# A change to a kernel

A Trainium2 kernel in raw Bass. Each change is traced through the code before it is run; then its result is given, and at the end why.

## The inputs

From the reference program:

~~~python
D_MODEL = 1024
BATCH = 1
SEQ = 512
DEPTH = 1
GRID_W = 64
CTX_LEN = 256
RMS_EPS = 1e-6
D_MIX = 2 * D_MODEL
HEAD_DIM = 64
SSD_WIDTH = D_MIX // 2
SSD_HEADS = SSD_WIDTH // HEAD_DIM
SSD_GROUPS = 4
SSD_HPG = SSD_HEADS // SSD_GROUPS
SSD_STATE = 128
SSD_CONV = 5
SSD_CHUNK = 128
SSD_CONV_DIM = SSD_WIDTH + 2 * SSD_GROUPS * SSD_STATE
HY_WIDTH = D_MIX - SSD_WIDTH
HY_HEADS = HY_WIDTH // HEAD_DIM
HY_ORDER = 2
HY_SHORT = 3
HY_EMB = 33
HY_BANDS = (HY_EMB - 1) // 2
HY_HIDDEN = 64
HY_TARGET = 1e-2
HY_FAST_DECAY = 0.3
HY_SLOW_DECAY = 1.5
HY_MAX_DECAY = math.log(HY_TARGET) / HY_FAST_DECAY
HY_MIN_DECAY = math.log(HY_TARGET) / HY_SLOW_DECAY
PEER_HEADS = 8
PEER_KEYS = 128
PEER_EXPERTS = PEER_KEYS * PEER_KEYS
PEER_TOPK = 16
PEER_DKEY = 256
PEER_BLOCK = 128
OFF_XBC = SSD_WIDTH
OFF_DT = OFF_XBC + SSD_CONV_DIM
OFF_HY = OFF_DT + 2 * SSD_HEADS
D_IN_PROJ = OFF_HY + (HY_ORDER + 1) * HY_WIDTH
DEPTH_2 = 2
N_EVEN = (DEPTH_2 + 1) // 2
N_ODD = DEPTH_2 // 2
def setup_inputs(seed=0):
    out = dict(first_inputs(seed))
    for name, value in second_inputs(seed + 1).items():
        if name != "x":
            out[name + "_2"] = value
    return out
def setup_inputs(seed=0):
    import zlib
    import numpy as np
    out = dict(_drawn_inputs(seed))
    spreads = {}
    factors = {'ssd_d': 2.803}
    for name, (base, spread) in spreads.items():
        noise = np.random.default_rng([zlib.crc32(name.encode()), seed]).standard_normal(out[name].shape)
        drawn = base * np.exp(spread * noise) if base else spread * noise
        out[name] = jnp.asarray(drawn.astype(out[name].dtype))
    for name, factor in factors.items():
        out[name] = (out[name] * factor).astype(out[name].dtype)
    return out
~~~

## The kernel

This version passes the check below. Parts that the changes do not touch are left out, as marked.

~~~python
import concourse.bass as bass
from concourse import mybir
# ... lines 3 to 8 stand in the diff
AX = mybir.AxisListType
class Queues:
    def __init__(self, nc, ctx):
        self.nc, self.ctx = nc, ctx
# ... lines 13 to 15 left out
        self.pend = {e: {} for e in self.q}
        for e in ("tensor", "vector", "scalar", "gpsimd"):
            self.sem(e)
    def sem(self, name):
        if name not in self.sems:
            self.sems[name] = self.ctx.enter_context(self.nc.semaphore("s_" + name))
            self.count[name] = 0
        return self.sems[name]
    def _waits(self, eng, deps):
        want = dict(self.pend[eng])
        self.pend[eng] = {}
# ... lines 27 to 35 left out
        for s, v in want.items():
            if v > self.seen[eng].get(s, 0):
                self.seen[eng][s] = v
                self.q[eng].append(("w", self.sems[s], v))
    def op(self, eng, fn, deps, inc=True):
# ... lines 41 to 45 left out
        self.q[eng].append(("o", fn, self.sems[eng], 1))
# ... lines 47 to 53 left out
    def P(self, fn, *deps, inc=True):
        return self.op("tensor", fn, deps, inc)
    def D(self, out, in_, name, *deps, eng="sync"):
        self.sem(name)
        self._waits(eng, deps)
        self.count[name] += 16
        self.q[eng].append(("o", lambda e: e.dma_start(out, in_), self.sems[name], 16))
        return (name, self.count[name])
    def barrier(self, *engines):
        for e in engines or ("tensor", "vector", "scalar", "gpsimd"):
            for s in ("tensor", "vector", "scalar", "gpsimd"):
                if self.count[s]:
                    self.pend[e][s] = self.count[s]
    def emit(self):
# ... lines 68 to 77 left out
        block.vector(lambda e: run(e, self.q["vector"]))
# ... lines 79 to 85 stand in the diff
    ("sinf", 2), ("hy_fb", 16), ("hy_norm", 8), ("norm2", 8), ("final_norm", 8), ("ln_g", 48), ("ln_b", 48),
# ... lines 87 to 93 left out
    at, out = 0, {}
# ... lines 95 to 99 left out
CST, NCST = layout(CST_COLS)
# ... lines 101 to 113 left out
class Program:
    def __init__(self, nc, T, stages, dumps=None):
        self.nc, self.T, self.stages, self.dumps = nc, T, stages, dumps
# ... lines 117 to 127 stand in the diff
        at, m = CST[name]
        return self.v(self.cst0 + at + k, m if n is None else n)
    def bank(self):
        b = self.nb
        self.nb = (self.nb + 1) % 8
        assert not self.busy[b], "bank in use"
        self.busy[b] = True
        return b
# ... lines 136 to 164 stand in the diff
        if op1 is None:
# ... lines 166 to 169 left out
    def cp(self, out, a, *deps, eng="vector"):
        return self.Q.op(eng, lambda e: e.tensor_copy(out, a), deps)
    def act(self, out, a, f, *deps, bias=0.0, scale=1.0):
        return self.Q.A(lambda e: e.activation(out, a, f, bias=bias, scale=scale), *deps)
# ... lines 174 to 179 left out
    def dump(self, name, ap, *deps):
        if self.dumps is not None:
            self.Q.barrier("gpsimd")
            o = self.nc.dram_tensor("dump_" + name, tuple(ap.shape), F32, kind="ExternalOutput").ap()
            t = self.Q.D(o, ap, "dump", deps, eng="gpsimd")
            for e in ("vector", "scalar", "tensor", "sync"):
                self.Q.pend[e]["dump"] = t[1]
            self.outtok = t
            self.dumps.append("dump_" + name)
    def begin(self):
# ... lines 190 to 213 stand in the diff
        t = self.ts(out, self.PS[b][:, 0:n], scale, ALU.mult, eps, ALU.add, deps)
# ... lines 215 to 217 left out
    def sumsq(self, srcs, n, sq, lhs, deps):
        b = self.bank()
        used = [None, None]
        for k, s in enumerate(srcs):
            q = self.v(sq + 512 * (k % 2), n)
# ... lines 223 to 229 stand in the diff
            b = self.bank()
            for k in range(nt):
                t = self.mm(self.PS[b][:, 0:n], ones, srcs[k], k == 0, k == nt - 1, deps[k], self.free[b])
            nd = [self.stt(dsts[k], self.PS[b][:, 0:n], -1.0 / (128 * nt), srcs[k], ALU.mult, ALU.add, t) for k in range(nt)]
            self.done(b, nd[-1])
            srcs, deps = dsts, nd
        b, t = self.sumsq(srcs, n, wk, ones, deps)
        r = self.v(wk + 1024, n)
        t = self.rstd(b, n, 1.0 / (128 * nt), eps, r, t)
        out = []
        for k in range(nt):
# ... lines 241 to 246 stand in the diff
        t = self.act(e, x, ACT.Abs, deps)
# ... lines 248 to 259 left out
    def modulation(self):
        sc = self.al(16)
# ... lines 262 to 271 stand in the diff
        self.done(b, t)
        for i, (a, nm) in enumerate(((8, "norm1"), (56, "norm1"), (32, "norm2"))):
            self.stt(self.v(self.COL + 8 * i, 8), self.v(self.MOD + a, 8), 1.0, self.prm(nm, 0, 8), ALU.add, ALU.mult, t)
        self.Q.barrier()
    def col(self, i, k):
        return self.v(self.COL + 8 * i + k, 1)
    def mod(self, m, k):
# ... lines 279 to 290 stand in the diff
        WDT = self.al(256)
        XNC = WKB
        xc = CHB
# ... lines 294 to 310 stand in the diff
                t = self.mm(PS[b][:, 32 * tt:32 * tt + 32], xnt(k, tt), self.v(WDT + 32 * k, 32), k == 0, k == 7, tw, self.free[b])
# ... lines 312 to 317 left out
        ta = self.act(self.v(S1, 32), self.prm("a_log", 0, 32), ACT.Exp, t)
        ta = self.ts(self.v(S1, 32), self.v(S1, 32), -1.0, ALU.mult, None, None, ta)
# ... lines 320 to 339 left out
        for o in range(16):
            ctx_too = o < 12
# ... lines 342 to 348 stand in the diff
            self.done(bs[0], t)
# ... lines 350 to 372 left out
        self.Q.barrier()
# ... lines 374 to 382 left out
        for d, order in ((0, (4, 5, 0, 1, 2)), (1, (5, 4, 3, 2, 1))):
# ... lines 384 to 413 left out
        self.Q.barrier("gpsimd", "vector")
# ... lines 415 to 420 left out
        self.Q.barrier()
# ... lines 422 to 425 left out
        for o in range(8):
# ... lines 427 to 470 left out
            ty = self.stt(y, y, self.prm("ssd_d", o), PS[by][:, :], ALU.mult, ALU.add, ty)
# ... lines 472 to 484 stand in the diff
                y = self.v(CHX + 512 * o, 512)
# ... lines 486 to 491 left out
            for o in (2 * g, 2 * g + 1):
                y = self.v(CHX + 512 * o, 512)
                t1 = self.stt(y, y, self.prm("ssd_norm", o), r, ALU.mult, ALU.mult, t)
# ... lines 495 to 502 stand in the diff
# ... lines 503 to 512 left out
    def shortconv(self, o, dst, wk, wst, deps=()):
        i = self.sc
        self.sc = (self.sc + 1) % 2
        b = self.bank()
        tok = self.group([self.PS[b][:, :]], [self.xn], 8, self.free[b])
        p = wk + 514 * i
        t = self.act(self.v(p + 1, 512), self.PS[b][:, :], ACT.Copy, tok, wst[i])
        self.done(b, t)
        t = self.ts(dst, self.v(p, 512), self.prm("hy_sw", o), ALU.mult, self.prm("hy_sb", o), ALU.add, t, deps)
        for j in (1, 2):
            t = self.stt(dst, self.v(p + j, 512), self.prm("hy_sw", 24 * j + o), dst, ALU.mult, ALU.add, t)
        wst[i] = t
        return t
    def sine(self, x, k, f, *deps):
# ... lines 527 to 529 left out
        for part in (6.28125, 0.0019350051879882812, 3.0199159819567e-07):
# ... lines 531 to 551 stand in the diff
        h = self.A[0:64, H2:H2 + 512]
# ... lines 553 to 555 left out
        for i, (w, r) in enumerate(((self.A[0:33, W12:W12 + 64], self.A[0:33, ZP:ZP + 512]),
# ... lines 557 to 560 left out
# ... lines 561 to 575 stand in the diff
            for half in range(2):
                self.Q.barrier("scalar")
# ... lines 578 to 599 left out
                for f in range(4):
# ... lines 601 to 621 left out
# ... lines 622 to 628 stand in the diff
                            tm = self.mm(PS[b][:, :], self.v(YF + 2048 * j + 512 * f + 128 * cc, 128),
                                         self.v(TB + 4096 + 2048 * j + 512 * f, 512), f == 0 and j == 0, f == 3 and j == 1, t4, self.free[b])
# ... lines 631 to 640 stand in the diff
                t = self.cp(hp.rearrange("p (r w) -> p r w", r=8), h.rearrange("p (w r) -> p r w", r=8), wkw)
                th = self.cp(h, hp, t, wh)
                wkw = [wkw, th]
                self.Q.barrier("tensor")
# ... lines 645 to 647 left out
        SQ, R = HF, HF + 1024
        self.Q.barrier()
        self.Q.barrier("sync")
        wr = [None, None]
        for o in range(8):
            vv = self.v(VC + 512 * o, 512)
            r = self.v(R + 512 * (o % 2), 512)
            b, t = self.sumsq([vv], 512, SQ, self.cst("bd64"), tv[o])
            t = self.rstd(b, 512, 1.0 / 64, 1e-6, r, t, wr[o % 2])
# ... lines 657 to 665 stand in the diff
        self.dump("h1", self.v(self.HX, 4096))
        self.top = self.base
    def totok4(self, SRC, DST, o, t):
        b = self.bank()
        for c in range(4):
            t1 = self.tr(self.PS[b][:, 128 * c:128 * c + 128], self.v(SRC + 512 * o + 128 * c, 128), t, self.free[b])
        d3 = self.v(DST, 4096).rearrange("p (c x) -> p c x", c=4)
        self.ut = self.cp(d3[:, :, 128 * o:128 * o + 128], self.PS[b][:, :].rearrange("p (c x) -> p c x", c=4), t1)
        self.done(b, self.ut)
# ... lines 675 to 691 stand in the diff
            tok = self.group([PS[b][:, :]], [hn], 8, nt, self.free[b])
# ... lines 693 to 695 left out
        Q.barrier("vector")
# ... lines 697 to 701 left out
        for tt in range(4):
# ... lines 703 to 758 left out
        Q.barrier()
        Q.barrier("sync")
        self.dump("et", self.v(ET, 1536))
        self.top = mark
# ... lines 763 to 765 left out
        wab, wst, tgw = [None] * 16, [None, None], []
        for t0 in range(0, 512, 4):
# ... lines 768 to 780 left out
            if t0 % 64 == 60:
# ... lines 782 to 815 stand in the diff
                    else:
                        t = self.tt(o, o, PS[b][:, :], ALU.add, tok, to[m])
                    if p == 0 and m == 0:
                        to = [None] * 8
                    to[m] = t
                    self.done(b, t)
                wv[p % 2] = tok
# ... lines 823 to 837 stand in the diff
            b = self.bank()
            tok = self.group([self.PS[b][:, :]], [src], K, deps, self.free[b])
            t = self.stt(self.H(o), self.PS[b][:, :], factor / self.ALPHA, self.H(o), ALU.mult, ALU.add, tok)
# ... lines 841 to 870 stand in the diff
        t = self.ts(dst, self.v(p, 512), self.prm(w, o), ALU.mult, self.prm(bias, o), ALU.add, t, deps)
        for j in (1, 2, 3):
            t = self.stt(dst, self.v(p + j, 512), self.prm(w, nw * j + o), dst, ALU.mult, ALU.add, t)
        wst[i] = t
# ... lines 875 to 880 stand in the diff
        tw = Q.D(self.v(RGW, 1024), T["rgw"], "rgw", eng="sync")
        tw2 = Q.D(self.v(WIF, 64), T["w_if"], "rgw", eng="sync")
        mark = self.top
        U, R, I_, GX = self.al(2048), self.al(2048), self.al(2048), self.al(2048)
        self.sc = 0
        z = [self.ms(self.v(PW + 515 * i, 3), 0.0) for i in range(2)]
        wst = [z, z]
# ... lines 888 to 891 left out
        tu = [self.conv4(self.v(U + 512 * o, 512), PW, wst, "rg_cw", 4, o, "rg_cb") for o in range(4)]
# ... lines 893 to 899 stand in the diff
        for g, dst, bias in ((0, R, "rg_ba"), (1, I_, "rg_bx")):
# ... lines 901 to 922 left out
        Q.barrier()
        self.top = mark
        QK, VT, SO, G4, GBC, EM = self.al(4096), self.al(2048), self.al(2048), self.al(4096), self.al(1024), self.al(1024)
        DW = self.al(2048)
        BC = SM + 16
# ... lines 928 to 957 left out
# ... lines 958 to 964 stand in the diff
            for c in range(4):
                t1 = self.tr(PS[b][:, 128 * c:128 * c + 128], self.v(VC + 512 * o + 128 * c, 128), t, self.free[b])
            tv = self.cp(self.v(VT, 2048).rearrange("p (c x) -> p c x", c=4)[:, :, 128 * o:128 * o + 128],
                         PS[b][:, :].rearrange("p (c x) -> p c x", c=4), t1)
# ... lines 969 to 975 stand in the diff
        wgb, wem, wdw, n = [None, None], [None, None], [tv] * 4, 0
        ty = []
        for h in range(4):
# ... lines 979 to 988 left out
            for j in range(4):
                N = 512 - 128 * j
# ... lines 991 to 1015 left out
            ty.append(t)
# ... lines 1017 to 1024 stand in the diff
        wr = [after, after]
# ... lines 1026 to 1039 left out
    def shifted(self, o, dst, wk, wst, mu):
# ... lines 1041 to 1047 stand in the diff
        t = self.tt(dst, self.v(p, 512), self.v(p + 1, 512), ALU.subtract, t)
        t = self.stt(dst, dst, mu, self.v(p + 1, 512), ALU.mult, ALU.add, t)
        wst[i] = t
        return t
    def tok4(self, src, dst, nt, o, deps, eng="vector"):
# ... lines 1053 to 1060 left out
    def odd(self):
        Q, PS, T = self.Q, self.PS, self.T
        YM = self.al(4096)
        WK, PW, PC = self.al(1536), self.al(1026), self.al(32)
# ... lines 1065 to 1067 left out
        R, K, KK = self.al(2048), self.al(2048), self.al(2048)
        AR, AT, BT, KT, VT = self.al(4096), self.al(2048), self.al(2048), self.al(2048), self.al(2048)
        mark = self.top
        V, LW, AV, CU = self.al(2048), self.al(2048), self.al(2048), self.al(2048)
        E1 = YM
# ... lines 1073 to 1078 stand in the diff
            t3.append(self.shifted(o, self.v(d, 512), PW, wst, self.prm("rk_mu", o)))
# ... lines 1080 to 1097 left out
        wr = [None, None]
# ... lines 1099 to 1133 left out
        for c in range(4):
# ... lines 1135 to 1141 left out
                         PS[b][:, :].rearrange("p (c x) -> p c x", c=4), ACT.Copy, t)
# ... lines 1143 to 1149 stand in the diff
            buf = bufs[sl]
            MQ, NQ, XT, X, Z, L, AU = (buf + a for a in (0, 1024, 2048, 2560, 3072, 3584, 4096))
# ... lines 1152 to 1248 left out
        Q.barrier()
        S = bufs[0]
# ... lines 1251 to 1263 left out
        ty = []
# ... lines 1265 to 1281 left out
            self.done(b, t1)
# ... lines 1283 to 1288 stand in the diff
        tw = Q.D(self.A[0:16, GB:GB + 256], T["gla_gB"], "gla", eng="scalar")
# ... lines 1290 to 1292 left out
        for at, n, f in proj:
# ... lines 1294 to 1300 stand in the diff
# ... lines 1301 to 1364 left out
        ty = []
# ... lines 1366 to 1379 left out
# ... lines 1380 to 1387 stand in the diff
    p = Program(nc, T, stages, dumps)
    with p.ctx:
# ... lines 1390 to 1394 left out
        if "inj" in T:
# ... lines 1396 to 1414 stand in the diff
        p.Q._waits("sync", [t])
        p.Q.emit()
def blocks(w):
    K, N = w.shape
    a = w.reshape(K // 128, 128, N // 128, 128).transpose(2, 0, 1, 3)
    return units(a.reshape(-1, 128, 128))
# ... lines 1421 to 1444 left out
        parts = [c, s, c.T / 512, s.T / 512]
        dft.append(np.concatenate([x.reshape(4, 128, 512).transpose(1, 0, 2).reshape(128, 2048) for x in parts], 1))
# ... lines 1447 to 1454 left out
def lay_out(I):
    I = {k: np.asarray(v) for k, v in I.items()}
# ... lines 1457 to 1459 left out
    P = {
        "c": cols(I["c"]), "cctx": cols(I["c_ctx"]), "b_mod": cols(I["b_mod"]), "norm1": cols(I["norm1"]),
        "ssd_cw": cols(I["ssd_conv_w"]), "ssd_cb": cols(I["ssd_conv_b"]), "a_log": row(I["ssd_a_log"]),
        "dt_bias": row(I["ssd_dt_bias"]), "ssd_d": cols(np.repeat(I["ssd_d"].reshape(-1), 64)),
        "ssd_norm": cols(I["ssd_norm"]), "hy_sw": cols(I["hy_short_w"]), "hy_sb": cols(I["hy_short_b"]),
        "hy_b1": pad(I["hy_b1"]), "hy_b2": pad(I["hy_b2"]),
# ... lines 1466 to 1476 left out
    prm = np.concatenate([P[n] for n, _ in PRM_COLS], 1)
# ... lines 1478 to 1480 left out
# ... lines 1481 to 1487 stand in the diff
# ... lines 1488 to 1519 left out
    T = {n: nc.dram_tensor(f"in_{n}", a.shape, F32, kind="ExternalInput").ap() for n, a in arrays.items()}
# ... lines 1521 to 1524 left out
~~~

## The check

Each version is built for the chip and then run in the instruction-level simulator with its race detector on. The run must end, and the outputs must be finite and agree with the reference within bounds. A version can fail by a data race, a semaphore race, a deadlock, NaN or inf, wrong values, a read of memory that it has not written, or a refusal by the build. The simulator fills memory that was never written with NaN and refuses most reads of bytes that still belong to an earlier tile.

## Change 1, to the kernel above

~~~diff
--- before.py
+++ after.py
@@ -3,6 +3,7 @@
 from contextlib import ExitStack
 import numpy as np
 F32 = mybir.dt.float32
+F32R = mybir.dt.float32r
 U32 = mybir.dt.uint32
 ALU = mybir.AluOpType
 ACT = mybir.ActivationFunctionType
@@ -79,7 +80,8 @@
         block.scalar(lambda e: run(e, self.q["scalar"]))
         block.gpsimd(lambda e: run(e, self.q["gpsimd"]))
         block.sync(lambda e: run(e, self.q["sync"]))
-RING = 6
+RS, RW = 3, 3
+RAW = ("w_mod",)
 PRM_COLS = [
     ("c", 8), ("cctx", 8), ("b_mod", 48), ("norm1", 8), ("ssd_cw", 80), ("ssd_cb", 16), ("a_log", 32),
     ("dt_bias", 32), ("ssd_d", 8), ("ssd_norm", 8), ("hy_sw", 72), ("hy_sb", 24), ("hy_b1", 1), ("hy_b2", 1),
@@ -117,11 +119,19 @@
         self.ctx = ExitStack()
     def al(self, n):
         at = self.top
-        self.top += n
+        self.top += (n + 7) // 8 * 8
         assert self.top <= self.size, (self.top, self.size)
         return at
     def v(self, at, n):
         return self.A[:, at:at + n]
+    def window(self, at, n):
+        if (at, n) not in self.windows:
+            self.windows[at, n] = self.nc.alloc_sbuf_tensor_at(f"R{at}_{n}", [128, n], F32R, offset=self.at0 + 4 * at)
+        self.live = [w for w in self.live if w[0] + w[1] <= at or w[0] >= at + n] + [(at, n)]
+        return self.windows[at, n][:, :]
+    def vr(self, at, n):
+        a, m = next(w for w in self.live if w[0] <= at and at + n <= w[0] + w[1])
+        return self.windows[a, m][:, at - a:at - a + n]
     def prm(self, name, k=0, n=1):
         return self.v(self.prm0 + PRM[name][0] + k, n)
     def cst(self, name, k=0, n=None):
@@ -136,29 +146,53 @@
     def done(self, b, *toks):
         self.busy[b] = False
         self.free[b] = list(toks)
-    def blk(self):
-        u, j = divmod(self.cur, 8)
-        self.cur += 1
-        return self.v(self.ring0 + 1024 * (u % RING) + 128 * j, 128), self.loaded[u], u, j == 7
-    def load_unit(self, u, *deps):
+    def load_unit(self, u):
         if u < len(self.units):
             name, i = self.units[u]
-            s = u % RING
-            self.loaded[u] = self.Q.D(self.v(self.ring0 + 1024 * s, 1024), self.T[name][i], f"ring{s}", *deps)
+            s = u % RS
+            self.loaded[u] = self.Q.D(self.v(self.st0 + 1024 * s, 1024), self.T[name][i], f"st{s}", self.st_free.get(u - RS))
+    def split_units(self, upto):
+        while self.next_split <= upto and self.next_split in self.loaded:
+            u = self.next_split
+            self.next_split += 1
+            if self.units[u][0] in RAW:
+                continue
+            st, wr = self.st0 + 1024 * (u % RS), self.wr0 + 2048 * (u % RW)
+            t = self.split(self.v(st, 1024), wr, wr + 1024, 1024, self.loaded[u], self.wr_free.get(u - RW))
+            self.splitted[u] = t
+            self.st_free[u] = t
+            self.load_unit(u + RS)
+    def split(self, src, hi, lo, n, *deps, hi_eng="scalar", lo_eng="vector"):
+        h, l = self.window(hi, n), self.window(lo, n)
+        hv = h.bitcast(F32)
+        t = self.act(h, src, ACT.Copy, deps) if hi_eng == "scalar" else self.cp(h, src, deps, eng=hi_eng)
+        return self.tt(l, src, hv, ALU.subtract, t, eng=lo_eng)
+    def released(self, u, tok):
+        self.wr_free[u] = tok
+        if self.units[u][0] in RAW:
+            self.st_free[u] = tok
+            self.load_unit(u + RS)
+        self.split_units(u + RW)
     def mm(self, out, lhsT, rhs, start, stop, *deps, inc=None):
         return self.Q.P(lambda e: e.matmul(out, lhsT, rhs, start=start, stop=stop), *deps,
                         inc=stop if inc is None else inc)
     def group(self, outs, rhss, K, *deps):
         tok = None
         for k in range(K):
-            w, loaded, u, last = self.blk()
+            u, j = divmod(self.cur, 8)
+            self.cur += 1
+            at = self.wr0 + 2048 * (u % RW) + 128 * j
+            hi, lo = self.vr(at, 128), self.vr(at + 1024, 128)
             for i, (o, r) in enumerate(zip(outs, rhss)):
-                fin = i == len(outs) - 1
-                tok = self.mm(o, w, r(k), k == 0, k == K - 1, loaded, deps,
-                              inc=fin and (k == K - 1 or last))
-            if last:
-                self.load_unit(u + RING, tok)
+                xh, xl = r(k)
+                self.mm(o, hi, xh, k == 0, False, self.splitted[u], deps, inc=False)
+                self.mm(o, hi, xl, False, False, inc=False)
+                tok = self.mm(o, lo, xh, False, k == K - 1, inc=i == len(outs) - 1 and (k == K - 1 or j == 7))
+            if j == 7:
+                self.released(u, tok)
         return tok
+    def pair(self, at, nt, w=512):
+        return lambda k: (self.vr(at + w * k, w), self.vr(at + w * (nt + k), w))
     def tt(self, out, a, b, op, *deps, eng="vector"):
         return self.Q.op(eng, lambda e: e.tensor_tensor(out, a, b, op), deps)
     def ts(self, out, a, s1, op0, s2=None, op1=None, *deps, eng="vector"):
@@ -190,24 +224,31 @@
         nc, ctx = self.nc, self.ctx
         self.Q = Queues(nc, ctx)
         self.size = 53100
-        self.A = ctx.enter_context(nc.sbuf_tensor("A", [128, self.size], F32))
+        self.at0 = (nc.sbuf_base + 63) // 64 * 64
+        self.A = nc.alloc_sbuf_tensor_at("A", [128, self.size], F32, offset=self.at0)
+        self.windows, self.live = {}, []
         self.PS = [ctx.enter_context(nc.psum_tensor(f"ps{i}", [128, 512], F32)) for i in range(8)]
         self.top, self.nb, self.busy, self.free = 0, 0, [False] * 8, [[] for _ in range(8)]
-        self.ring0 = self.al(1024 * RING)
+        self.st0 = self.al(1024 * RS)
+        self.wr0 = self.al(2048 * RW)
         self.prm0 = self.al(NPRM)
         self.cst0 = self.al(NCST)
         self.units = [(n, i + j) for n, i, m in stream_order(self.stages) for j in range(m)]
-        self.loaded, self.cur = {}, 0
+        self.loaded, self.cur, self.next_split = {}, 0, 0
+        self.st_free, self.wr_free, self.splitted = {}, {}, {}
         self.tp = self.Q.D(self.v(self.prm0, NPRM), self.T["prm"], "prm", eng="scalar")
         self.tc = self.Q.D(self.v(self.cst0, NCST), self.T["cst"], "cst", eng="scalar")
-        for u in range(RING):
+        for u in range(RS):
             self.load_unit(u)
+        self.split_units(RW - 1)
         for e in ("vector", "scalar", "tensor", "gpsimd"):
             self.Q.pend[e].update({"prm": 16, "cst": 16})
         self.MOD = self.al(96)
         self.COL = self.al(64)
         self.HX = self.al(4096)
         self.base = self.top
+        self.HR = self.base
+        self.HODD = self.base + 17960
     def H(self, k):
         return self.v(self.HX + 512 * k, 512)
     def rstd(self, b, n, scale, eps, out, *deps):
@@ -223,7 +264,7 @@
             t = self.act(q, s, ACT.Square, used[k % 2], deps[k] if isinstance(deps, list) and len(deps) == len(srcs) else deps)
             used[k % 2] = self.mm(self.PS[b][:, 0:n], lhs, q, k == 0, k == len(srcs) - 1, t, self.free[b], inc=True)
         return b, used[(len(srcs) - 1) % 2]
-    def norm(self, srcs, dsts, n, gains, shifts, eps, wk, deps, mean=False):
+    def norm(self, srcs, dsts, n, gains, shifts, eps, wk, deps, mean=False, parts=None):
         ones = self.cst("ones")
         nt = len(srcs)
         if mean:
@@ -241,6 +282,9 @@
             u = self.stt(dsts[k], srcs[k], gains[k], r, ALU.mult, ALU.mult, t)
             if shifts is not None:
                 u = self.act(dsts[k], dsts[k], ACT.Identity, u, bias=shifts[k])
+            if parts is not None:
+                u = [u, self.split(dsts[k], parts + n * k, parts + n * (nt + k), n, u,
+                                   lo_eng="gpsimd" if k % 2 else "vector")]
             out.append(u)
         return out
     def softplus(self, x, e, w, p, *deps):
@@ -262,10 +306,24 @@
         pc = self.prm("c", 0, 16).rearrange("p (a k) -> p k a", a=2)
         s = self.v(sc, 16).rearrange("p (k a) -> p k a", a=2)
         t = self.act(s, pc, ACT.Silu)
+        ROW = self.al(6144)
+        tr = []
+        for n in range(12):
+            b = self.bank()
+            for k in range(8):
+                u, j = divmod(self.cur, 8)
+                self.cur += 4
+                w = self.v(self.st0 + 1024 * (u % RS) + 128 * j, 512)
+                tok = self.mm(self.PS[b][0:2, :], self.v(sc + 2 * k, 2), w, k == 0, k == 7, self.loaded[u], t, self.free[b], inc=True)
+                if j == 4:
+                    self.released(u, tok)
+            tr.append(self.cp(self.A[0:2, ROW + 512 * n:ROW + 512 * n + 512], self.PS[b][0:2, :], tok))
+            self.done(b, tr[-1])
         b = self.bank()
         ps = self.PS[b]
         for o in range(48):
-            tok = self.group([ps[:, 2 * o:2 * o + 2]], [lambda k: self.v(sc + 2 * k, 2)], 8, t, self.free[b])
+            tok = self.Q.P(lambda e, o=o: e.transpose(ps[:, 2 * o:2 * o + 2], self.A[0:2, ROW + 128 * o:ROW + 128 * o + 128],
+                                                      self.A[0:2, self.cst0:self.cst0 + 2]), tr, self.free[b])
         m3 = self.v(self.MOD, 96).rearrange("p (a o) -> p o a", a=2)
         t = self.tt(m3, ps[:, 0:96].rearrange("p (o a) -> p o a", a=2),
                     self.prm("b_mod", 0, 48).unsqueeze(2).to_broadcast([128, 48, 2]), ALU.add, tok)
@@ -279,12 +337,14 @@
         return self.v(self.MOD + 8 * m + k, 1)
     def first(self):
         Q, PS, T = self.Q, self.PS, self.T
+        top = self.top
         self.modulation()
-        XN = self.al(4096)
+        self.top = top
         CHX = self.al(4096)
         mark = self.top
         CHB, CHC = self.al(3072), self.al(2048)
         XTOK, BTOK, XDF, HS = self.al(6144), self.al(3072), self.al(4096), self.al(8192)
+        XN = HS
         WKB = self.al(2048)
         WK = self.HX
         DT, AA, AC, DTE, ET, DW, S1, S2, S3 = (self.al(192) for _ in range(9))
@@ -294,17 +354,23 @@
         tx = Q.D(self.v(self.HX, 4096).rearrange("p (k t) -> p k t", k=8), T["xT"].rearrange("(k p) t -> p k t", p=128), "x", eng="scalar")
         tcx = Q.D(self.v(xc, 2048).rearrange("p (k t) -> p k t", k=8), T["ctxT"].rearrange("(k p) t -> p k t", p=128), "x2", eng="scalar")
         tw = Q.D(self.v(WDT, 256), T["w_dt"], "wdt", eng="scalar")
-        nt = self.norm([self.H(k) for k in range(8)], [self.v(XN + 512 * k, 512) for k in range(8)], 512,
-                       [self.col(0, k) for k in range(8)], [self.mod(0, k) for k in range(8)], 1e-6, XTOK, [tx] * 8)
-        ntc = self.norm([self.v(xc + 256 * k, 256) for k in range(8)], [self.v(XNC + 256 * k, 256) for k in range(8)], 256,
+        nt = self.norm([self.H(k) for k in range(8)], [self.v(CHX + 512 * k, 512) for k in range(8)], 512,
+                       [self.col(0, k) for k in range(8)], [self.mod(0, k) for k in range(8)], 1e-6, XTOK, [tx] * 8, parts=XN)
+        ntc = self.norm([self.v(xc + 256 * k, 256) for k in range(8)], [self.v(BTOK + 256 * k, 256) for k in range(8)], 256,
                         [self.col(1, k) for k in range(8)], [self.v(self.MOD + 48 + k, 1) for k in range(8)], 1e-6, XTOK + 1536, [tcx] * 8)
+        for k in range(8):
+            self.split(self.v(BTOK + 256 * k, 256), WKB + 256 * k, XDF + 2048 + 256 * k, 256, ntc[k])
         self.Q.barrier()
-        self.dump("xn", self.v(XN, 4096))
-        def xn(k):
-            return self.v(XN + 512 * k, 512)
-        self.xn = xn
+        self.dump("xn", self.v(CHX, 4096))
+        xnd = self.nc.dram_tensor("normed", (128, 4096), F32, kind="Internal").ap()
+        txs = Q.D(xnd, self.v(CHX, 4096), "xns", nt)
+        for e in ("scalar", "vector"):
+            Q.pend[e]["xns"] = 16
+        self.xn = self.pair(XN, 8)
+        def xnc(k):
+            return self.vr(WKB + 256 * k, 256), self.vr(XDF + 2048 + 256 * k, 256)
         def xnt(k, tt):
-            return self.v(XN + 512 * k + 128 * tt, 128) if tt < 4 else self.v(XNC + 256 * k + 128 * (tt - 4), 128)
+            return self.v(CHX + 512 * k + 128 * tt, 128) if tt < 4 else self.v(BTOK + 256 * k + 128 * (tt - 4), 128)
         b = self.bank()
         for tt in range(6):
             for k in range(8):
@@ -342,7 +408,7 @@
             i = o % 2
             bs = [self.bank()] + ([self.bank()] if ctx_too else [])
             outs = [PS[bs[0]][:, 0:512]] + ([PS[bs[1]][:, 0:256]] if ctx_too else [])
-            rh = [xn, lambda k: self.v(XNC + 256 * k, 256)][:len(bs)]
+            rh = [self.xn, xnc][:len(bs)]
             tok = self.group(outs, rh, 8, self.free[bs[0]], self.free[bs[-1]])
             pb, ab = PB + 776 * i, AB + 772 * i
             t = self.act(self.v(pb + 2, 512), PS[bs[0]][:, 0:512], ACT.Copy, tok, wpb[i])
@@ -472,13 +538,19 @@
             self.done(by, ty)
         self.Q.barrier()
         self.dump("y", self.v(CHX, 4096))
+        self.top = mark
+        XN = self.al(8192)
+        self.xn = self.pair(XN, 8)
+        XR = self.al(4096)
+        tx = Q.D(self.v(XR, 4096), xnd, "xnr", txs, eng="scalar")
+        tn = [self.split(self.v(XR + 512 * k, 512), XN + 512 * k, XN + 4096 + 512 * k, 512, tx) for k in range(8)]
         ZW, SQ, R = WK, WK + 1024, WK + 2048
         wz, wr = [None] * 2, [None, None]
         for g in range(4):
             ty = []
             for o in (2 * g, 2 * g + 1):
                 b = self.bank()
-                tok = self.group([PS[b][:, :]], [xn], 8, self.free[b])
+                tok = self.group([PS[b][:, :]], [self.xn], 8, tn, self.free[b])
                 zz = self.v(ZW + 512 * (o % 2), 512)
                 t = self.act(zz, PS[b][:, :], ACT.Silu, tok, wz[o % 2])
                 self.done(b, t)
@@ -495,8 +567,8 @@
             wr[g % 2] = t1
         self.Q.barrier()
         self.dump("ossd", self.v(CHX, 4096))
-        self.top = mark
-        self.hyena(CHX)
+        self.top = mark + 8192
+        self.hyena(CHX, mark)
     def to_tok(self, o, dl, dc, t, XTOK, BTOK):
         dst, w, at = (XTOK, 1024, 128 * o) if o < 8 else (BTOK, 512, 128 * (o - 8))
         b, b2 = self.bank(), self.bank()
@@ -531,21 +603,44 @@
             t = self.stt(x, k, -part, x, ALU.mult, ALU.add, t)
         t = self.ts(x, x, 3.1415925, ALU.min, -3.1415925, ALU.max, t)
         return self.act(x, x, ACT.Sin, t)
-    def hyena(self, OS):
+    def hyena(self, OS, low):
         Q, PS, T = self.Q, self.PS, self.T
         VC = self.al(4096)
         UT = self.al(4096)
-        mark = self.top
-        TB = self.al(8192)
-        HF = self.al(4096)
-        YF = self.al(4096)
-        KW = self.al(2048)
         WK = self.al(1028)
-        DEC, W3 = self.HX, self.HX + 2048
-        H2, XO, W12, ZP = self.al(512), self.al(1024), self.al(128), KW
+        XP = self.al(2048)
         self.sc = 0
         z = [self.ms(self.v(WK + 514 * i + a, 1), 0.0) for i in range(2) for a in (0, 513)]
         wst = [z, z]
+        xd = self.nc.dram_tensor("factors", (16, 128, 512), F32, kind="Internal").ap()
+        tv, tfac, wxp = [], [], [None] * 4
+        for o in range(24):
+            if o < 8:
+                tv.append(self.shortconv(o, self.v(VC + 512 * o, 512), WK, wst))
+                if o:
+                    self.totok4(VC, UT, o - 1, tv[o - 1])
+                continue
+            if o == 8:
+                self.totok4(VC, UT, 7, tv[7])
+            at = self.v(XP + 512 * (o % 4), 512)
+            t = self.shortconv(o, at, WK, wst, wxp[o % 4])
+            wxp[o % 4] = Q.D(xd[o - 8], at, f"xp{o % 4}", t, eng="gpsimd")
+            tfac.append(wxp[o % 4])
+        self.dump("vc", self.v(VC, 4096))
+        Q.barrier()
+        for e in ("scalar", "gpsimd"):
+            for i in range(4):
+                Q.pend[e][f"xp{i}"] = 64
+        keep = self.top
+        self.top = low
+        HF = self.al(4096)
+        YF = self.al(4096)
+        assert self.top <= keep
+        self.top = keep
+        TB = self.al(8192)
+        KW = self.al(2048)
+        DEC, W3 = self.HX, self.HX + 2048
+        H2, XO, W12, ZP = self.al(512), XP, self.al(128), KW
         tz = [Q.D(self.A[0:33, ZP:ZP + 512], T["zpos"], "hz", eng="scalar"),
               Q.D(self.A[0:33, W12:W12 + 64], T["hy_w1"], "hz", eng="scalar"),
               Q.D(self.A[0:64, W12 + 64:W12 + 128], T["hy_w2"], "hz", eng="scalar")]
@@ -561,15 +656,8 @@
             self.done(b, t)
             t = self.sine(h, kk, P64("sinf", i), t)
         th = t
-        tv = []
-        for o in range(8):
-            tv.append(self.shortconv(o, self.v(VC + 512 * o, 512), WK, wst))
-            if o:
-                self.totok4(VC, UT, o - 1, tv[o - 1])
-        self.totok4(VC, UT, 7, tv[7])
         wh = wy = wkw = None
-        self.dump("vc", self.v(VC, 4096))
-        wtb = []
+        wxo = [None] * 4
         for order in range(2):
             self.Q.barrier("scalar")
             tt = Q.D(self.v(TB, 8192), T["dft"][order], "dft", eng="scalar")
@@ -622,7 +710,7 @@
                     wkw = [t4, td2]
                 for cc in range(4):
                     o = 4 * half + cc
-                    tx1 = self.shortconv(8 * (order + 1) + o, self.v(XO + 512 * (cc % 2), 512), WK, wst)
+                    tx1 = Q.D(self.v(XO + 512 * cc, 512), xd[8 * order + o], f"xo{cc}", tfac, wxo[cc], eng="gpsimd")
                     b = self.bank()
                     for f in range(4):
                         for j in range(2):
@@ -631,10 +719,8 @@
                     vv = self.v(VC + 512 * o, 512)
                     t = self.stt(vv, vv, self.prm("hy_fb", 8 * order + o), PS[b][:, :], ALU.mult, ALU.add, tm)
                     self.done(b, t)
-                    t = self.tt(vv, vv, self.v(XO + 512 * (cc % 2), 512), ALU.mult, t, tx1)
-                    tv[o] = t
-                    if order == 0 and half == 1:
-                        pass
+                    t = self.tt(vv, vv, self.v(XO + 512 * cc, 512), ALU.mult, t, tx1)
+                    tv[o] = wxo[cc] = t
                 wy = tm
             if order == 0:
                 hp = self.A[0:64, KW:KW + 512]
@@ -657,9 +743,14 @@
             wr[o % 2] = self.stt(vv, vv, self.prm("hy_norm", o), r, ALU.mult, ALU.mult, t)
         tx = Q.D(self.v(self.HX, 4096).rearrange("p (k t) -> p k t", k=8), T["xT"].rearrange("(k p) t -> p k t", p=128), "x", eng="sync")
         src = [OS + 512 * k for k in range(8)] + [VC + 512 * k for k in range(8)]
+        assert TB + 8192 <= self.size
+        Q.barrier()
+        self.top = UT
+        OP = self.al(16384)
+        to = [self.split(self.v(src[k], 512), OP + 512 * k, OP + 8192 + 512 * k, 512, lo_eng="gpsimd" if k % 2 else "vector") for k in range(16)]
         for o in range(8):
             b = self.bank()
-            tok = self.group([PS[b][:, :]], [lambda k: self.v(src[k], 512)], 16, wr, self.free[b])
+            tok = self.group([PS[b][:, :]], [self.pair(OP, 16)], 16, to, self.free[b])
             t = self.stt(self.H(o), PS[b][:, :], self.mod(2, o), self.H(o), ALU.mult, ALU.add, tok, tx)
             self.done(b, t)
         self.Q.barrier()
@@ -675,17 +766,18 @@
         return self.ut
     def peer(self):
         Q, PS, T = self.Q, self.PS, self.T
-        HN = self.al(4096)
+        HN = self.HR
+        self.top = HN + 8192
+        dense = self.top
         ET = self.al(1536)
         mark = self.top
         QT, SK, SC, S2, CA, CB = self.al(8192), self.al(256), self.al(2048), self.al(2048), self.al(2048), self.al(2048)
         V16, I16, IF, SV, CI, CJ, EG, M8 = (self.al(256) for _ in range(8))
         WK = SC
         ts = Q.D(self.v(SK, 256), T["subk"], "subk", eng="scalar")
-        nt = self.norm([self.H(k) for k in range(8)], [self.v(HN + 512 * k, 512) for k in range(8)], 512,
-                       [self.col(2, k) for k in range(8)], [self.mod(3, k) for k in range(8)], 1e-6, WK, [None] * 8)
-        def hn(k):
-            return self.v(HN + 512 * k, 512)
+        nt = self.norm([self.H(k) for k in range(8)], [self.v(CA + 512 * k, 512) for k in range(8)], 512,
+                       [self.col(2, k) for k in range(8)], [self.mod(3, k) for k in range(8)], 1e-6, WK, [None] * 8, parts=HN)
+        hn = self.pair(HN, 8)
         tq = []
         for o in range(16):
             b = self.bank()
@@ -782,34 +874,42 @@
                 t = Q.D(gd[tg], self.v(STG + 8192 * (tg % 2), 8192), f"gw{tg % 2}", t)
                 wst[tg % 2] = t
                 tgw.append(t)
-        self.top = mark
-        OUT, GB, AC = self.al(4096), self.al(8192), self.al(8192)
+        self.top = dense
+        OUT, TM, GB, AC = self.al(4096), self.al(1024), self.al(6144), self.al(16384)
         Q.barrier("sync", "scalar", "vector", "tensor")
         gv = gd.rearrange("g i x -> i g x")
-        def load_g(g, *deps):
-            return Q.D(self.v(GB + 4096 * (g % 2), 4096).rearrange("p (g x) -> p g x", g=8), gv[:, :, 512 * g:512 * g + 512],
-                       f"gr{g % 2}", *deps)
-        wg = [load_g(0, tgw), load_g(1)]
-        ta, wv = {}, [None, None]
+        wg, rg = {}, {}
+        def load_g(n):
+            if n < 32:
+                wg[n] = Q.D(self.v(GB + 2048 * (n % 3), 2048).rearrange("p (g x) -> p g x", g=8), gv[:, :, 256 * n:256 * n + 256],
+                            f"gr{n % 3}", tgw, rg.get(n - 3))
+        for n in range(3):
+            load_g(n)
+        ta, wv, wtm = {}, [None, None], [None, None]
         for g in range(17):
             if g < 16:
-                gb = self.v(GB + 4096 * (g % 2), 4096).rearrange("p (g j t) -> p g j t", g=8, j=8)
                 ta[g] = []
                 for j in range(8):
+                    n, jj = 2 * g + j // 4, j % 4
+                    if jj == 2 and n:
+                        load_g(n + 2)
+                    gb = self.v(GB + 2048 * (n % 3), 2048).rearrange("p (g j t) -> p g j t", g=8, j=4)
                     b = self.bank()
                     tok = self.group([PS[b][:, :]], [hn], 8, self.free[b])
-                    ac = self.v(AC + 4096 * (g % 2) + 512 * j, 512)
-                    t = self.act(ac, PS[b][:, :], ACT.Gelu, tok, wv[g % 2], tgw if g == 0 else None)
+                    ac = self.v(TM + 512 * (j % 2), 512)
+                    t = self.act(ac, PS[b][:, :], ACT.Gelu, tok, wtm[j % 2], tgw if g == 0 else None)
                     self.done(b, t)
                     a3 = ac.rearrange("p (g t) -> p g t", g=8)
-                    ta[g].append(self.tt(a3, a3, gb[:, :, j, :], ALU.mult, t, wg[g % 2]))
-                if g + 2 < 16:
-                    wg[g % 2] = load_g(g + 2, ta[g][-1])
+                    t = rg[n] = self.tt(a3, a3, gb[:, :, jj, :], ALU.mult, t, wg[n])
+                    at = AC + 8192 * (g % 2) + 512 * j
+                    wtm[j % 2] = self.split(ac, at, at + 4096, 512, t, wv[g % 2], tgw if g == 0 else None,
+                                            lo_eng="gpsimd")
+                    ta[g].append(wtm[j % 2])
             if g:
                 p = g - 1
                 for m in range(8):
                     b = self.bank()
-                    tok = self.group([PS[b][:, :]], [lambda j: self.v(AC + 4096 * (p % 2) + 512 * j, 512)], 8, ta[p], self.free[b])
+                    tok = self.group([PS[b][:, :]], [self.pair(AC + 8192 * (p % 2), 8)], 8, ta[p], self.free[b])
                     o = self.v(OUT + 512 * m, 512)
                     if p == 0:
                         t = self.cp(o, PS[b][:, :], tok)
@@ -823,15 +923,18 @@
         self.dump("pe", self.v(OUT, 4096))
         tr = [self.stt(self.H(k), self.v(OUT + 512 * k, 512), self.mod(5, k), self.H(k), ALU.mult, ALU.add, to[k]) for k in range(8)]
         self.norm([self.H(k) for k in range(8)], [self.H(k) for k in range(8)], 512,
-                  [self.prm("final_norm", k) for k in range(8)], None, 1e-6, AC, tr)
+                  [self.prm("final_norm", k) for k in range(8)], None, 1e-6, AC, tr, parts=self.HR)
         Q.barrier()
         self.dump("x1", self.v(self.HX, 4096))
         self.top = self.base
     ALPHA = 4.0 ** 0.25
-    def ln(self, i, wk, deps):
+    def ln(self, i, wk, deps, parts):
         return self.norm([self.H(k) for k in range(8)], [self.H(k) for k in range(8)], 512,
                          [self.prm("ln_g", 8 * i + k) for k in range(8)], [self.prm("ln_b", 8 * i + k) for k in range(8)],
-                         1e-5 / self.ALPHA ** 2, wk, deps, mean=True)
+                         1e-5 / self.ALPHA ** 2, wk, deps, mean=True, parts=parts)
+    def split_tiles(self, src, at, nt, *deps):
+        return [self.split(self.v(src + 512 * k, 512), at + 512 * k, at + 512 * (nt + k), 512, deps,
+                           lo_eng="gpsimd" if k % 2 else "vector") for k in range(nt)]
     def add_back(self, src, K, factor, *deps):
         out = []
         for o in range(8):
@@ -841,30 +944,35 @@
             self.done(b, t)
             out.append(t)
         return out
-    def ffn(self, i):
+    def ffn(self, i, parts):
         PS = self.PS
-        HB = self.al(22 * 512)
+        self.top = self.HR + 8192
+        HB = self.al(22 * 1024)
         WK = self.al(1536)
+        TM = self.al(1024)
+        hr = self.pair(self.HR, 8)
         th = []
+        wtm = [None, None]
         for f in range(22):
             bg, bu = self.bank(), self.bank()
-            tg = self.group([PS[bg][:, :]], [self.H], 8, self.free[bg])
-            hb = self.v(HB + 512 * f, 512)
-            t = self.act(hb, PS[bg][:, :], ACT.Silu, tg)
+            tg = self.group([PS[bg][:, :]], [hr], 8, self.free[bg])
+            hb = self.v(TM + 512 * (f % 2), 512)
+            t = self.act(hb, PS[bg][:, :], ACT.Silu, tg, wtm[f % 2])
             self.done(bg, t)
-            tu = self.group([PS[bu][:, :]], [self.H], 8, self.free[bu])
+            tu = self.group([PS[bu][:, :]], [hr], 8, self.free[bu])
             t = self.tt(hb, hb, PS[bu][:, :], ALU.mult, t, tu)
             self.done(bu, t)
-            th.append(t)
-        t = self.add_back(lambda k: self.v(HB + 512 * k, 512), 22, 0.5, th)
-        self.ln(i, WK, t)
+            wtm[f % 2] = self.split(hb, HB + 512 * f, HB + 512 * (22 + f), 512, t, lo_eng="gpsimd")
+            th.append(wtm[f % 2])
+        t = self.add_back(self.pair(HB, 22), 22, 0.5, th)
+        self.ln(i, WK, t, parts)
         self.Q.barrier()
         self.top = self.base
     def conv4(self, dst, wk, wst, w, nw, o, bias, *deps):
         i = self.sc
         self.sc = (self.sc + 1) % 2
         b = self.bank()
-        tok = self.group([self.PS[b][:, :]], [self.H], 8, self.free[b])
+        tok = self.group([self.PS[b][:, :]], [self.pair(self.HR, 8)], 8, self.free[b])
         p = wk + 515 * i
         t = self.act(self.v(p + 3, 512), self.PS[b][:, :], ACT.Copy, tok, wst[i])
         self.done(b, t)
@@ -875,6 +983,8 @@
         return t
     def even(self):
         Q, PS, T = self.Q, self.PS, self.T
+        hr = self.pair(self.HR, 8)
+        self.top = self.HR + 8192
         YM = self.al(4096)
         WK, PW, SM = self.al(1536), self.al(1030), self.al(64)
         RGW, WIF = self.al(1024), self.al(64)
@@ -893,7 +1003,7 @@
         tg = []
         for o in range(4):
             b = self.bank()
-            tok = self.group([PS[b][:, :]], [self.H], 8, self.free[b])
+            tok = self.group([PS[b][:, :]], [hr], 8, self.free[b])
             t = self.act(self.v(GX + 512 * o, 512), PS[b][:, :], ACT.Gelu_apprx_tanh, tok)
             self.done(b, t)
         tg = t
@@ -958,7 +1068,7 @@
         VC = DW
         for o in range(4):
             b = self.bank()
-            tok = self.group([PS[b][:, :]], [self.H], 8, self.free[b])
+            tok = self.group([PS[b][:, :]], [hr], 8, self.free[b])
             t = self.act(self.v(VC + 512 * o, 512), PS[b][:, :], ACT.Copy, tok)
             self.done(b, t)
             b = self.bank()
@@ -969,7 +1079,7 @@
             self.done(b, tv)
         for o in range(4):
             b = self.bank()
-            tok = self.group([PS[b][:, :]], [self.H], 8, self.free[b])
+            tok = self.group([PS[b][:, :]], [hr], 8, self.free[b])
             tso = self.act(self.v(SO + 512 * o, 512), PS[b][:, :], ACT.Sigmoid, tok)
             self.done(b, tso)
         sc = float(128 ** -0.5)
@@ -1017,8 +1127,9 @@
         self.head_norm([YM + 2048 + 512 * h for h in range(4)], "ones", 128, 1e-6, "ml_norm", None, WK, DW, ty, after=wdw)
         t = self.tt(self.v(YM + 2048, 2048), self.v(YM + 2048, 2048), self.v(SO, 2048), ALU.mult, tso, self.hn_tok)
         self.dump("yml", self.v(YM + 2048, 2048))
-        t = self.add_back(lambda k: self.v(YM + 512 * k, 512), 8, 1.0, t)
-        self.ln(1, WK, t)
+        t = self.split_tiles(YM, QK, 8, t, ty)
+        t = self.add_back(self.pair(QK, 8), 8, 1.0, t)
+        self.ln(1, WK, t, self.HR)
         Q.barrier()
         self.top = self.base
     def head_norm(self, tiles, mat, n, eps, gain, shift, wk, r2, deps, after=None):
@@ -1041,7 +1152,7 @@
         i = self.sc
         self.sc = (self.sc + 1) % 2
         b = self.bank()
-        tok = self.group([self.PS[b][:, :]], [self.H], 8, self.free[b])
+        tok = self.group([self.PS[b][:, :]], [self.pair(self.HODD, 8)], 8, self.free[b])
         p = wk + 513 * i
         t = self.act(self.v(p + 1, 512), self.PS[b][:, :], ACT.Copy, tok, wst[i])
         self.done(b, t)
@@ -1073,6 +1184,9 @@
         self.sc = 0
         z = [self.ms(self.v(PW + 513 * i, 1), 0.0) for i in range(2)]
         wst = [z, z]
+        assert AT == self.HODD
+        hxd = self.nc.dram_tensor("waiting", (128, 4096), F32, kind="Internal").ap()
+        ths = Q.D(hxd, self.v(self.HX, 4096), "hxs")
         t3 = []
         for o in range(12):
             d = (R, K, V)[o // 4] + 512 * (o % 4)
@@ -1143,7 +1257,9 @@
             self.done(b, t)
         Q.barrier()
         self.top = mark
-        WT, HH = self.al(2048), self.al(2048)
+        WT, HH = self.HX, self.HX + 2048
+        for e in ("vector", "scalar"):
+            Q.pend[e]["hxs"] = 16
         bufs = [self.al(4608) for _ in range(2)]
         wb = [None, None]
         def head(h, sl):
@@ -1283,6 +1399,12 @@
         self.dump("yrk", self.v(YM, 2048))
         Q.barrier()
         self.top = top0
+        for e in ("sync", "scalar"):
+            Q.barrier(e)
+        HR = self.al(8192)
+        hr = self.pair(HR, 8)
+        thx = Q.D(self.v(self.HX, 4096), hxd, "hxl", ths)
+        tsp = self.split_tiles(self.HX, HR, 8, thx)
         GQ, GK, BC, VC, SO = self.al(1024), self.al(1024), self.al(1024), self.al(2048), self.al(2048)
         KE, VT, KT, AT, KV, S = self.al(1024), self.al(2048), self.al(1024), self.al(2048), self.al(2048), self.al(2048)
         E1, E2, GB, WG, GD, DC = self.al(1024), self.al(1024), self.al(256), self.al(128), self.al(512), self.al(16)
@@ -1294,7 +1416,7 @@
             tp[at] = []
             for o in range(n):
                 b = self.bank()
-                tok = self.group([PS[b][:, :]], [self.H], 8, self.free[b])
+                tok = self.group([PS[b][:, :]], [hr], 8, tsp, self.free[b])
                 t = self.act(self.v(at + 512 * o, 512), PS[b][:, :], f, tok)
                 self.done(b, t)
                 tp[at].append(t)
@@ -1380,8 +1502,9 @@
         self.head_norm([YM + 2048 + 512 * h for h in range(4)], "ones", 128, 1e-5, "gla_norm", None, WK, E1, ty)
         t = self.tt(self.v(YM + 2048, 2048), self.v(YM + 2048, 2048), self.v(SO, 2048), ALU.mult, self.hn_tok)
         self.dump("ygla", self.v(YM + 2048, 2048))
-        t = self.add_back(lambda k: self.v(YM + 512 * k, 512), 8, 1.0, t)
-        self.ln(4, WK, t)
+        t = self.split_tiles(YM, HR, 8, t, ty)
+        t = self.add_back(self.pair(HR, 8), 8, 1.0, t)
+        self.ln(4, GQ, t, self.HR)
         Q.barrier()
         self.top = self.base
 def build(nc, T, stages, dumps=None):
@@ -1396,19 +1519,21 @@
             t = p.Q.D(p.v(p.HX, 4096).rearrange("p (k t) -> p k t", k=8), T["inj"].rearrange("(k p) t -> p k t", p=128), "inj")
             for e in ("vector", "scalar", "tensor", "gpsimd"):
                 p.Q.pend[e].update({"inj": 16})
+            p.split_tiles(p.HX, p.HR, 8, t)
+            p.Q.barrier()
         if "even" in stages:
-            p.ffn(0)
+            p.ffn(0, p.HR)
             p.dump("a0", p.v(p.HX, 4096))
             p.even()
             p.dump("b0", p.v(p.HX, 4096))
-            p.ffn(2)
+            p.ffn(2, p.HR)
             p.dump("c0", p.v(p.HX, 4096))
         if "odd" in stages:
-            p.ffn(3)
+            p.ffn(3, p.HODD)
             p.dump("a1", p.v(p.HX, 4096))
             p.odd()
             p.dump("b1", p.v(p.HX, 4096))
-            p.ffn(5)
+            p.ffn(5, None)
             p.dump("c1", p.v(p.HX, 4096))
         p.Q.barrier("sync")
         t = p.Q.D(T["out"].rearrange("(k p) t -> p k t", p=128), p.v(p.HX, 4096).rearrange("p (k t) -> p k t", k=8), "out")
@@ -1481,7 +1606,7 @@
     out = {
         "prm": np.ascontiguousarray(prm), "cst": cst, "dft": dft, "zpos": zpos, "decay": decay,
         "xT": np.ascontiguousarray(I["x"][0].T), "ctxT": np.ascontiguousarray(I["ctx"][0].T),
-        "w_mod": blocks(I["w_mod"][0]),
+        "w_mod": np.ascontiguousarray(I["w_mod"][0].reshape(4, 2, 128, 12, 512).transpose(3, 0, 2, 1, 4)).reshape(48, 128, 1024),
         "w_in": blocks(np.concatenate([w_in[:, 1024:3072], w_in[:, :1024], w_in[:, 3104:]], 1)),
         "w_dt": kp(w_in[:, 3072:3104]), "w_out": blocks(I["w_out"][0]),
         "hy_w1": I["hy_w1"][0], "hy_w2": I["hy_w2"][0], "hy_w3": I["hy_w3"][0],
~~~

### Trace

1. Hunks in order.
   - F32R; `RING` becomes `RS, RW = 3, 3`; `RAW`.
   - `al` rounds to 8; `window`/`vr` place fp32r tensors over A.
   - `load_unit`, `split_units`, `split`, `released`; `group` issues three matmuls per block.
   - `begin`: `st0`, `wr0`, `HR`, `HODD`. `norm` gains `parts`.
   - `modulation`: row products, then 48 transposes.
   - `first`: XN over HS, norm result in CHX, DRAM copy `normed` (sem `xns`), reload through XR.
   - `hyena`: factors go to DRAM (`xp0..3`) and return (`xo0..3`); OP holds the split pairs.
   - `peer`: HN at HR, three GB slots, TM, AC of 16384.
   - `ln`, `ffn`, `conv4`, `even`: pairs at HR.
   - `odd`: pair at HODD, `waiting` copy (sem `hxs`), WT/HH placed over HX, reload on `hxl`.
   - `build`: split of the injected input. `lay_out`: new w_mod order.

2. Weight ring. Does every consumed unit have a split?
   - Units 0..2 load, and raw ones are skipped.
   - At `released(45)` unit 48 loads, `split_units(48)` splits it, and unit 51 loads into slot 0 behind `st_free[48]`.
   - `released(46)` and `released(47)` split 49 and 50 and load 52 and 53. `released(48)` splits 51 behind `wr_free[48]`.
   - Each load on `st{s}` follows the reader of the previous load on that semaphore, so the counts cannot mix.
   - Every wait names a token already emitted, so these queues form no cycle.
   - With K = 22 a unit can end inside a group. `inc=... (k == K - 1 or j == 7)` makes that token real.

3. Modulation. The transpose (3,0,2,1,4) gives unit 4n+a with two 512-column halves for k = 2a and 2a+1. `self.cur += 4` gives j = 0, 4, and release at j == 4 follows the second half. Twelve n times four units is 48. The output is [2,512], one bank. The transposes take [2,128] and write two columns each. They use `cst0` as identity, and the table's first entry is not printed.

4. `first`. `normed` is read from CHX with dependency `nt`, and `Q.pend[e]["xns"] = 16` holds vector and scalar before CHX is rewritten.
   - Context hi is in WKB and lo in XDF+2048. The places of PB and AB are left out.
   - The second XN and XR take mark..mark+12288 after a full barrier, and the reload waits `txs`.
   - hyena's VC then covers XR, after the barrier before `dump("ossd")`. Closed on the printed lines.

5. `hyena` factors. For o = 8..23 the write goes to `xd[o - 8]`; the reads use `xd[8*order + o]`. The indices agree.
   - Each XP slot is refilled only with `wxp[o % 4]` among the dependencies. The loads wait on `tfac`, whose four semaphores reach 64.
   - XO reuse waits `wxo[cc]`. Could the first XO load meet the sine scratch `kk`? Its definition is in left-out lines, so this stays open.
   - OP runs from UT for 16384 words. OS lies below VC, and VC ends at UT, so the split sources are untouched.

6. `peer` GB slots. Pieces 0, 1, 2 are preloaded. At n = 1, jj = 2, `load_g(3)` waits `rg[0]`; at n = 2 piece 4 waits `rg[1]`; at n = 31 the index 33 is refused by `n < 32`. A piece is 8 x 256 = 2048 words, viewed as g 8, j 4, t 64. TM reuse waits `wtm`; AC reuse waits `wv[g % 2]`, set at p = g-2. These close.

7. `ffn(3, p.HODD)`. HB covers base+8192..base+30720, and the parts at base+17960..base+26152 fall inside it. Are HB's readers finished? The parts depend on `rstd`, which depends on ones-matmuls issued after all `add_back` matmuls. TensorE matmuls complete in program order, as the Trainium skill's TensorE page states. Closed.

8. `odd`, the new copy: `ths = Q.D(hxd, self.v(self.HX, 4096), "hxs")`. The default engine is sync and no dependency is passed. Who last wrote HX?
   - In `ffn(3)`, `self.ln(i, WK, t, parts)` rewrites all eight H tiles. It centres them, scales them with `self.stt(dsts[k], ...)` on vector, then shifts them with `self.act(dsts[k], dsts[k], ACT.Identity, ...)` on scalar.
   - After it stands `self.Q.barrier()`, whose default list is `("tensor", "vector", "scalar", "gpsimd")`. `pend["sync"]` gains nothing.
   - `p.dump("a1", ...)` adds a wait only when `dumps` is not None.

9. Might an older sync wait cover it? The last sync entries of `ffn(3)` are weight loads emitted by `split_units` inside `add_back`. At the last release, unit last+3 is split behind the last `add_back` matmul, and load last+6 waits that split.
   - That wait reaches the end of the `add_back` matmuls. It does not reach the stt on H(7), nor any step of `ln`: mean, centring, rstd, gain, shift.
   - So sync may issue the 2 MiB copy while vector and scalar are rewriting HX.
   - The first weight load released by `shifted` is emitted after `ths`, so it cannot help.

10. Could the left-out part of `odd` before R, K, KK order sync? Three lines are unseen, and HODD's arithmetic (4096 + 1536 + 1032 + 32 + X + 6144 + 4096 = 17960) gives X = 1024, so they hold an allocation. No printed line near them puts a barrier on sync. `even` issues a sync DMA in the same position without one; its destination is old HB space, which step 9's wait does cover. HX is not covered by it.

11. Later uses. Vector and scalar wait `hxs` before WT/HH overwrite HX, and the reload waits `ths` with `Q.barrier(e)` for sync and scalar. Those orders protect the end of the copy and leave its start free. `ln(4, GQ, t, self.HR)` overlaps the tail of local HR only after its matmuls. Closed.

12. Weighing. Most reuses carry a token or a full barrier. The `hxs` copy has a read of HX and writes of HX by vector and scalar with nothing printed between them. A race detector should meet this before any comparison of values. What remains is the chance that the unseen lines of `odd` hold a sync barrier, plus the open sine scratch question, which would also be a race. The forecast is a data race on HX at the start of `odd`.

Verdict before the run: it fails with a data race (chance of passing: 27 in 100).

### Result

The version failed with a data race.

~~~text
RaceCondition: Single-core race (core 0)
READ(A_49) without proper synchronization with prior op WRITE(A_49) which is DVE instruction #3490, but this READ is only synchronized with DVE instructions through #3489. The current op is SDMA packets on HWDGE queue of SP (qSPDynamicHW) engines 0,1,2,3,4,5,6,7,8,9,10,11,12,13,14,15 (#665 on engine 0).
Prior Instruction I-28286 : DVE TensorScalarPtr wait:S[s_tensor]>=2054 out=[dt.float32@A_49_set+16160:[[53100, 128], [1, 512]]] in=[dt.float32@ps6_set:[[512, 128], [1, 512]], 0.35355339059327373, dt.float32@A_49_set+16160:[[53100, 128], [1, 512]]] op0=AluOpType.mult reverse0=False op1=AluOpType.add reverse1=False apply_transpose=False is_tensor_scalar_addr=False is_scalar_tensor_tensor=True is_tensor_tensor_scan=False negate_second_output=False  update:S[s_vector]++1
Current Instruction I-36168 :  SP DMACopy out=[dt.float32@waiting_set:[[4096, 128], [1, 4096]]] in=[dt.float32@A_49_set+12576:[[53100, 128], [1, 4096]]] queue=qSPDynamicHW mode=Copy oob_is_err=True cce_op=AluOpType.bypass single_packet=False ant_dge_precooked=True  update:S[s_hxs]+=16
~~~

## Trying a fix

Step 8 of the trace found this fault. The `waiting` copy reads A from 12576, which is HX. DVE #3490, the `add_back` stt, writes 16160 = 12576 + 3584, which is H(7). Sync holds vector only through #3489. A repair must make sync wait for all of `ffn(3)`, including `ln`.

~~~diff
--- before.py
+++ after.py
@@ -1187,4 +1187,5 @@
         assert AT == self.HODD
         hxd = self.nc.dram_tensor("waiting", (128, 4096), F32, kind="Internal").ap()
+        Q.barrier("sync")
         ths = Q.D(hxd, self.v(self.HX, 4096), "hxs")
         t3 = []
~~~

The barrier gives sync the current counts of all four engines, so the copy starts after the last gain and shift of `ln` on HX. None of that work needs a weight load queued behind the copy, so no cycle forms, and no space is added. The risk is a second fault later in `odd`, in the WT/HH overlay, the HODD pair or the reload, where many lines are left out. The printed orders there look complete. Chance of passing: 80 in 100.

The patched version passed the check.

The run confirms that sync now waits for the writers of HX, and no second fault showed; the patched version was not run on a chip. The patch cures the fault and keeps the whole change. It also waits for the splits in `ln`, slightly more order than the copy needs. "A repair must make sync wait" is too strong: issuing the copy from a queue that the barrier at the end of `ffn` names would do too.

## Why change 1 failed

The deciding rule comes from the code: a barrier holds only the queues it names, and the default list omits sync. Before the change H stayed in place in HX, so no copy had to be ordered. The Trainium skill's architecture page says that engines run in parallel and synchronize only through semaphores. A chip could therefore save H before its last add or before its layer norm (not run).

The trace in hindsight. The forecast was right. Steps 8 and 9 decided it, and both hold.

Step 11 is false in "overlaps the tail of local HR". Local HR starts above YM, hence at least 4096 words past base, while `self.HR` ends at base + 8192, so only the low end of local HR can be overlapped.

Step 10 rested on left-out lines; the message settles that they hold no ordering of sync with the write of H(7). Step 5's open sine scratch question stands in the same lines in the patched version, which passed the race detector.

To carry over. When a change adds a DMA that saves a live buffer, check that its issuing queue is among those the preceding barrier names or that the writers' tokens are passed. If neither holds, compare the last wait that queue already holds with the buffer's last write.
